# A change to a kernel

A Trainium2 kernel in raw Bass. Each change is traced through the code before it is run; then its result is given, and at the end why.

## The inputs

From the reference program:

~~~python
D_MODEL = 1024
BATCH = 1
SEQ = 1024
DEPTH = 2
DEC_BATCH = 8
DEC_SEQ = 1
PAST_LEN = 8192
PAGE_SIZE = 128
CONV_W = 4
D_RG = D_MODEL
RG_HEADS = 8
RG_BW = D_RG // RG_HEADS
RG_C = 8.0
D_ML = D_MODEL
ML_HEADS = 4
ML_DH = D_ML // ML_HEADS
D_RET = D_MODEL
RET_HEADS = 4
RET_DH = D_RET // RET_HEADS
N_BRANCH = 3
CHUNK = 128
ROPE_BASE = 10000.0
EPS = 1e-6
IN_SPLITS = (D_RG, D_RG, D_ML, D_ML, D_RET, D_RET, D_RET, D_RET, N_BRANCH * D_MODEL)
D_IN = 2 * D_RG + 2 * D_ML + 4 * D_RET + N_BRANCH * D_MODEL
kernel_name = 'hybrid_rglru_mlstm_retention_step'
~~~

The reference program's inputs, by name, type and shape:

~~~text
x_prompt: float32 [1, 1024, 1024]
x_sample: float32 [8, 1, 1024]
c_prompt: float32 [1, 1024]
c_sample: float32 [8, 1024]
state_rg_h: float32 [2, 8, 1024]
state_rg_conv: float32 [2, 8, 3, 1024]
state_ml_C: float32 [2, 8, 4, 256, 256]
state_ml_n: float32 [2, 8, 4, 256]
state_ml_m: float32 [2, 8, 4]
state_ml_conv: float32 [2, 8, 3, 1024]
state_ret_S: float32 [2, 8, 4, 256, 256]
w_ada: float32 [2, 1024, 3072]
b_ada: float32 [2, 3072]
norm_pre: float32 [2, 1024]
norm_post: float32 [2, 1024]
w_in: float32 [2, 1024, 11264]
rg_conv_w: float32 [2, 4, 1024]
rg_conv_b: float32 [2, 1024]
rg_w_a: float32 [2, 8, 128, 128]
rg_b_a: float32 [2, 1024]
rg_w_x: float32 [2, 8, 128, 128]
rg_b_x: float32 [2, 1024]
rg_lambda: float32 [2, 1024]
ml_conv_w: float32 [2, 4, 1024]
ml_conv_b: float32 [2, 1024]
ml_w_q: float32 [2, 4, 256, 256]
ml_w_k: float32 [2, 4, 256, 256]
ml_w_v: float32 [2, 4, 256, 256]
ml_w_if: float32 [2, 3072, 8]
ml_b_if: float32 [2, 8]
ml_skip: float32 [2, 1024]
ml_gn: float32 [2, 1024]
ret_gn: float32 [2, 1024]
w_out: float32 [2, 1024, 1024]
~~~

## The kernel

This version passes the check below. Parts that the changes do not touch are left out, as marked.

~~~python
from contextlib import ExitStack
import numpy as np
import concourse.bass as bass
from concourse import mybir
F32 = mybir.dt.float32
F32R = mybir.dt.float32r
ACT = mybir.ActivationFunctionType
ALU = mybir.AluOpType
P = 128
DEPTH, D, SEQ, NB = 2, 1024, 1024, 8
T = SEQ + NB
KT = D // P
NG, GW = 3, T // 3
HEADS, DH, CONV = 4, 256, 4
CH, NC = 128, SEQ // 128
EPS = 1e-6
# ... lines 17 to 24 stand in the diff
_o = 0
for _n, _w in (("b_ada", 24), ("norm_pre", 8), ("norm_post", 8), ("rg_conv_w", 32), ("rg_conv_b", 8),
# ... lines 27 to 31 left out
CR, CD = 8, 64
DMA_CREDIT = ("xsp0", "xsp1", "cs_st0", "cs_st1", "st_out")
N_PROJ = 3 * (NIN + NOUT)
# ... lines 35 to 46 left out
def build(nc, io):
    with ExitStack() as ctx:
        def sb(name, shape, dt=F32):
            return ctx.enter_context(nc.sbuf_tensor(name, shape, dt))
# ... lines 51 to 57 left out
        uH = sb("uH", [P, KT, T], F32R)
        uL = sb("uL", [P, KT, T], F32R)
        xm = sb("xm", [P, KT, T])
        wraw = [sb(f"wraw{s}", [P, KT * P]) for s in range(2)]
        wH = [sb(f"wH{s}", [P, KT, P], F32R) for s in range(2)]
        wL = [sb(f"wL{s}", [P, KT, P], F32R) for s in range(2)]
# ... lines 64 to 71 stand in the diff
        nsp = sb("nsp", [P, 2, KT])
        rcs = sb("rcs", [P, KT, 3, NB])
        mcs = sb("mcs", [P, KT, 3, NB])
        rcsn = sb("rcsn", [P, KT, 3, NB])
        mcsn = sb("mcsn", [P, KT, 3, NB])
# ... lines 77 to 83 left out
        mc = sb("mc", [4, 10])
        mcols = sb("mcols", [4, 3, NC])
        exr = sb("exr", [4, 4, NB])
        smx = sb("smx", [4, 4, NB])
# ... lines 88 to 91 left out
        fj = [sb(f"fj{s}", [P, 2, HCOL]) for s in range(2)]
# ... lines 93 to 95 left out
        sm = sb("sm", [P, 64])
# ... lines 97 to 99 left out
        W_SIZE = 15720
        work = sb("work", [P, W_SIZE])
# ... lines 102 to 107 stand in the diff
        xt = [wv(T * (5 + i), T) for i in range(2)]
        wt = [wv(12000 + 1536 * i, 1536).rearrange("p (m j i) -> p m j i", m=3, j=2) for i in range(2)]
        xj = [wv(1036 * i, 1035) for i in range(2)]
# ... lines 111 to 118 stand in the diff
        qt = wv(0, 2 * T).rearrange("p (a t) -> p a t", a=2)
        kt = wv(2 * T, 2 * T).rearrange("p (a t) -> p a t", a=2)
        vt = wv(4 * T, 2 * T).rearrange("p (a t) -> p a t", a=2)
        tg = [wv((6 + i) * T, T) for i in range(3)]
# ... lines 123 to 135 left out
        hn = wv(B1 + 2053, 257)
        wqk = wv(B1, 1024).rearrange("p (m i j) -> p m i j", m=2, i=2)
        rtmp = [wv(B1 + T * i, T) for i in range(2)]
# ... lines 139 to 157 stand in the diff
                eng.sem_inc(S[n], CD if n in DMA_CREDIT else CR)
        def settle(eng):
            eng.sem_inc(S["settled"], 1)
        def pcol(name, i, n=1):
# ... lines 162 to 169 stand in the diff
        def load_state(sp, n8, b):
            sp.wait_ge(S[f"cs_st{b % 2}"], CD + 64 * n8 + 16 * (b // 2))
            settle(sp)
            sp.wait_ge(S["hs_mm"], CR + 8 * n8 + b - 1)
            settle(sp)
            sp.dma_start(cst[b % 2][:, :, :], io["st_in"][n8, :, b]).then_inc(S[f"cs_in{b % 2}"], 16)
        @block.sync
        def _(sp):
            open_balance(sp, "sp")
            for dst, name in ((ident, "ident"), (ones, "ones"), (mask, "mask"), (rcol, "rcol"),
                              (cT, "cT")):
                sp.dma_start(dst[:], io[name]).then_inc(S["const_in"], 16)
            sp.dma_start(dret[:, :, :], io["dret"]).then_inc(S["const_in"], 16)
# ... lines 183 to 190 stand in the diff
                    sp.dma_start(dst[:], io[name][l]).then_inc(S["par_in"], 16)
                sp.dma_start(io["xkeep"], xm[:, :, :]).then_inc(S["spill"], 16)
                for h in range(HEADS):
                    sp.wait_ge(S["ab_mm"], CR + 4 * l + h - 1)
                    sp.dma_start(wt[h % 2].rearrange("p m j i -> p (m j i)"), io["wqkvT"][l, h]).then_inc(S[f"wt_in{h % 2}"], 16)
                with sp.Fori(0, KT // 2) as i:
                    for s in range(2):
                        j = 2 * i + s
                        sp.wait_ge(S["evac"], CR + evs(l, XML0 + j, 2))
# ... lines 200 to 216 stand in the diff
                sp.dma_start(io["p_conv"][l], pcn[:, :, :, :]).then_inc(S["out_st"], 16)
                for ml in (False, True):
                    with sp.Fori(0, HEADS) as h:
# ... lines 220 to 222 left out
                        if ml:
                            sp.wait_ge(S["br_done"], CR + n8)
                            sp.wait_ge(S["xsp0"], CD + 128 * (l + 1))
                            sp.wait_ge(S["xsp1"], CD + 128 * (l + 1))
# ... lines 227 to 246 left out
                for k in range(KT):
# ... lines 248 to 252 left out
                    sp.dma_start(xt[k % 2], io["xkeep"][:, k, :]).then_inc(S[f"xt_in{k % 2}"], 16)
                sp.wait_ge(S["out_st"], 96 * (l + 1))
                sp.wait_ge(S["st_out"], CD + 48 * 8 * (l + 1))
                for s in range(2):
                    sp.wait_ge(S[f"cs_st{s}"], CD + 64 * 8 * (l + 1))
                sp.sem_inc(S["sdone"], 1)
            sp.wait_ge(S["ldone"], CR + DEPTH)
            for k in range(KT):
                sp.dma_start(io["y"][k], xm[:, k, :]).then_inc(S["x_in"], 16)
            sp.wait_ge(S["x_in"], 48 * KT)
# ... lines 263 to 274 stand in the diff
                    pool.tensor_scalar(wH[s][:, :, :], raw, 1.0, 1.0, ALU.mult, ALU.mult).then_inc(S["hi_done"], 1)
                    pool.wait_ge(S["hi_done"], CR + t + 1)
# ... lines 277 to 286 stand in the diff
            def proj_group(l, t, s, g, hi=uH, lo=uL, bank=None, lag=3):
                if g == 0:
                    pe.wait_ge(S["split"], CR + l * NT + t + 1)
                pe.wait_ge(S["evac"], CR + evs(l, t, g) - lag)
                for k in range(KT):
                    for n, (w, x) in enumerate(((wH, hi), (wL, hi), (wH, lo))):
                        mm = pe.matmul(psum[:, g if bank is None else bank, 0:GW], w[s][:, k, :], x[:, k, g * GW:(g + 1) * GW],
                                       start=(k == 0 and n == 0), stop=(k == KT - 1 and n == 2))
                mm.then_inc(S["mm"], 1)
# ... lines 296 to 331 stand in the diff
                            c = (m // 2) * 16 + i * 8
                            mm = pe.matmul(psum[:, TK, c:c + 8], wt[h % 2][:, m, jj, i * P:(i + 1) * P],
                                           wif[:, 8 * m + 2 * h + jj, :], start=(n in (0, 4)), stop=(n in (3, 5)))
                    mm.then_inc(S["ab_mm"], 1)
# ... lines 336 to 354 stand in the diff
                        for m in range(3):
                            proj(l, RG0 + 6 * i + 3 * s + m, (3 * s + m) % 2)
# ... lines 357 to 359 left out
                        if s == 0:
                            pe.wait_ge(S["rows_in"], CR + l + 1)
# ... lines 362 to 382 left out
                def stage_a(n8, c, ml):
                    cs = slice(c * CH, (c + 1) * CH)
# ... lines 385 to 398 left out
                def stage_b(n8, c, ml):
                    cs, e = slice(c * CH, (c + 1) * CH), 257 if ml else 256
# ... lines 401 to 440 left out
                    mm.then_inc(S["red_mm"], 1)
                def chunks(l, h, n8, t0, ml):
# ... lines 443 to 449 stand in the diff
                        if slot == 0 and ml:
                            for d in range(2):
# ... lines 452 to 457 left out
                        if slot >= NC:
                            if slot == NC:
                                pe.wait_ge(S["kv_out"], CR + 8 * n8 + NC)
                            sample_sum(n8, slot - NC)
                settle(pe)
                with pe.Fori(0, HEADS) as h:
                    n8 = 8 * l + h
# ... lines 465 to 471 stand in the diff
                    chunks(l, h, n8, t0 + 6, False)
                settle(pe)
                with pe.Fori(0, HEADS) as h:
                    n8 = 8 * l + 4 + h
                    t0 = ML0 + 4 * h
                    pe.wait_ge(S["selh"], CR + 4 * l + h + 1)
                    pe.wait_ge(S["ht_done"], CR + 8 * n8)
                    pe.wait_ge(S["red_out"], CR + n8)
# ... lines 480 to 486 stand in the diff
                    for n in range(12):
                        m, a, g = n // 6, (n // 3) % 2, n % 3
# ... lines 489 to 492 left out
                        mm.then_inc(S["qk_mm"], 1)
# ... lines 494 to 509 left out
                with pe.Fori(0, KT // 2) as i:
                    for s in range(2):
                        proj(l, OUT0 + 2 * i + s, s)
                    for s in range(2):
                        pe.wait_ge(S["osq"], CR + KT * l + 2 * i + s + 1)
                        for g in range(NG):
                            mm = pe.matmul(psum[:, ST + g, 0:GW], ones[:, :], tok(sq[s], g), start=False, stop=True,
                                           skip_group_check=True)
                        mm.then_inc(S["osq_used"], 1)
        @block.scalar
        def _(act):
            open_balance(act, "act")
            def activate(*args, **kw):
                made = act.activation(*args, **kw)
                act.drain()
                return made
            def evacuate(l, t, dst, func=ACT.Copy, scale=1.0, groups=(0, 1, 2)):
                for g in groups:
# ... lines 528 to 552 stand in the diff
                    activate(tmp_n[k % 2][:, 0:SEQ], tmp_n[k % 2][:, 0:SEQ], ACT.Identity, bias=ada[:, k, 0:1],
                                   scale=s1[:, k, 0:1])
                    activate(uH[:, k, :], tmp_n[k % 2], ACT.Copy).then_inc(S["uH_ready"], 1)
                act.wait_ge(S["fold_zero"], CR + l + 1)
                for h in range(HEADS):
                    act.wait_ge(S["ab_mm"], CR + 4 * l + h + 1)
                    src = psum[:, TK, 0:32].rearrange("p (a i c) -> p a i c", a=2, i=2)
                    activate(fold[:, :, 2 * h:2 * h + 2, 0:4], src[:, :, :, 0:4], ACT.Copy)
                    activate(fold[:, :, 2 * h:2 * h + 2, 32:36], src[:, :, :, 4:8], ACT.Copy).then_inc(S["ab_out"], 1)
                act.wait_ge(S["xj_pad"], CR + l + 1)
                with act.Fori(0, KT // 2) as i:
                    for s in range(2):
                        n = KT * l + 2 * i + s
                        act.wait_ge(S["gp_done"], CR + n - 1)
                        act.wait_ge(S[f"xsp{s}"], CD + 32 * (4 * l + i))
                        evacuate(l, XML0 + 2 * i + s, xj[s][:, 3:3 + T])
# ... lines 569 to 582 stand in the diff
                        n = KT * l + j
                        t = RG0 + 3 * j
# ... lines 585 to 589 left out
                        activate(rg["sz"], rg["z"], ACT.Sigmoid).then_inc(S["rg_sig"], 1)
                        for g in range(NG):
                            act.wait_ge(S["rg_mm"], CR + 3 * n + g + 1)
# ... lines 593 to 598 left out
                        activate(rg["r"], rg["a"], ACT.Square).then_inc(S["rg_sq2"], 1)
                        act.wait_ge(S["rg_fac"], CR + n + 1)
                        activate(rg["t"], rg["r"], ACT.Sqrt, scale=1.0).then_inc(S["rg_sqrt"], 1)
                for a in range(2):
                    act.wait_ge(S["tr_mm"], CR + 2 * l + a + 1)
# ... lines 604 to 609 stand in the diff
                    q, cs = n // 3, slice((n % 3) * GW, (n % 3 + 1) * GW)
                    if n == 0:
                        act.wait_ge(S["br_done"], CR + n8)
                    if n >= 3:
# ... lines 614 to 621 stand in the diff
                        if slot < NC:
                            b = slot
                            act.wait_ge(S["kv_mm"], CR + 8 * n8 + slot + 1)
# ... lines 625 to 635 stand in the diff
                            act.wait_ge(S["h_ready"], CR + 8 * n8 + c)
# ... lines 637 to 644 stand in the diff
                    n8 = 8 * l + h
                    t0 = RET0 + 10 * h
                    act.wait_ge(S["ps_mm"], CR + 8 * n8)
                    act.wait_ge(S["rg_y"], CR + KT * (l + 1))
                    for a in range(2):
                        evacuate(l, t0 + a, qt[:, a, :])
                    for a in range(2):
                        evacuate(l, t0 + 2 + a, kt[:, a, :], scale=DH ** -0.5)
# ... lines 653 to 659 stand in the diff
                with act.Fori(0, HEADS) as h:
                    n8 = 8 * l + 4 + h
# ... lines 662 to 668 stand in the diff
                        dst = (qt, kt)[n // 6][:, (n // 3) % 2, :]
                        activate(tok(dst, n % 3), psum[:, TK + n % 4, 0:GW], ACT.Copy,
                                       scale=(1.0, DH ** -0.5)[n // 6]).then_inc(S["qk_ev"], 1)
                    act.wait_ge(S["vs_mm"], CR + 4 * l + h + 1)
                    activate(qs[:, 2, :, :].rearrange("p a b -> p (a b)"), psum[:, PS, 0:16], ACT.Copy).then_inc(S["vs_out"], 1)
# ... lines 674 to 696 left out
        def _(dve):
# ... lines 698 to 704 left out
            tt, ts, stt_, cp, rec, scan, memset, bn_stats, bn_aggr, nop = map(fenced, (
# ... lines 706 to 713 left out
            def conv(x, y, name, j, state, new, pout):
# ... lines 715 to 717 left out
                for tap in (2, 1, 0):
                    stt_(y[:, 0:SEQ], x[:, tap:tap + SEQ], pcol(w, tap * KT + j), y[:, 0:SEQ], ALU.mult, ALU.add)
                    stt_(y[:, SEQ:T].unsqueeze(1), state[:, bass.ds(j, 1), tap, :], pcol(w, tap * KT + j),
                         y[:, SEQ:T].unsqueeze(1), ALU.mult, ALU.add)
                cp(new[:, bass.ds(j, 1), 0:2, :], state[:, bass.ds(j, 1), 1:3, :])
# ... lines 723 to 732 stand in the diff
                memset(fold, 0.0).then_inc(S["fold_zero"], 1)
                lam = pcol("rg_lambda", 0, KT)
                stt_(sm[:, 16:24], lam, -1.0, lam, ALU.mult, ALU.max).then_inc(S["lam_abs"], 1)
                dve.wait_ge(S["lam_exp"], CR + l + 1)
# ... lines 737 to 743 left out
                ts(nsp[:, 0, :], sm[:, 48:56], -RG_C, None, ALU.mult)
                ts(nsp[:, 1, :], sm[:, 48:56], RG_C, None, ALU.mult)
                dve.wait_ge(S["sq_used"], CR + KT * (l + 1))
# ... lines 747 to 753 stand in the diff
                tt(gpo[:, :, :], ada[:, 2 * KT:, :], pcol("norm_post", 0, KT).unsqueeze(2).to_broadcast([P, KT, 10]),
                   ALU.mult).then_inc(S["ada_ready"], 1)
                def low(k):
                    dve.wait_ge(S["uH_ready"], CR + 2 * KT * l + k + 1)
                    tt(uL[:, k, :], tmp_n[k % 2], uH[:, k, :].bitcast(F32), ALU.subtract).then_inc(S["plane_ready"], 1)
                for k in range(KT):
# ... lines 760 to 762 left out
                    tt(t_[:, SEQ:T], t_[:, SEQ:T], ada[:, k, 1:9], ALU.add).then_inc(S["tmp_ready"], 1)
# ... lines 764 to 771 left out
                with dve.Fori(0, KT // 2) as i:
                    for s in range(2):
                        j = 2 * i + s
                        n = KT * l + j
                        dve.wait_ge(S["gp_done"], CR + n - 1)
                        dve.wait_ge(S[f"xsp{s}"], CD + 32 * (4 * l + i))
                        cp(fj[s][:, :, :].unsqueeze(2), fold[:, :, bass.ds(j, 1), :])
                        dve.wait_ge(S["evac"], CR + evs(l, XML0 + j, 2))
                        conv(xj[s], yj[s], "ml", j, mcs, mcsn, 1).then_inc(S["conv_done"], 1)
                        dve.wait_ge(S["sig_done"], CR + n + 1)
# ... lines 782 to 790 stand in the diff
                ts(R[3], R[2], 2.0, None, ALU.add)
                rec(R[3], R[3])
                tt(R[3], R[2], R[3], ALU.mult)
# ... lines 794 to 796 left out
                cs = [slice(c * CH, (c + 1) * CH) for c in range(NC)]
# ... lines 798 to 809 left out
                tt(exr[:, 0, :], mc[:, 0:NC], R[9][:, CH - 1:SEQ:CH], ALU.subtract)
                tt(smx[:, 0, :], R[6][:, SEQ:T], mm0[:, :], ALU.add)
                tt(smx[:, 1, :], smx[:, 0, :], R0[:, SEQ:T], ALU.max)
# ... lines 813 to 820 stand in the diff
                        j = 2 * i + s
                        n = KT * l + j
                        dve.wait_ge(S["evac"], CR + evs(l, RG0 + 3 * j, 2))
                        dve.wait_ge(S["rg_mm"], CR + 3 * n)
# ... lines 825 to 838 left out
                def chunks(l, h, n8, t0, ml):
                    e = 257 if ml else 256
                    for slot in range(NC + 2):
                        if slot < NC:
                            sample_value(n8, slot)
                        if slot < NC:
                            c = slot
                            dve.wait_ge(S["kv_out"], CR + 8 * n8 + c + 1)
                            dve.wait_ge(S["ps_mm"], CR + 8 * n8 + c - 1)
# ... lines 848 to 851 left out
                            ts(vw[c % 2][:, 0:e], vtok[c % 2][:, 0:e], w, None, ALU.mult).then_inc(S["vw_done"], 1)
                            dve.wait_ge(S["st_mm"], CR + 8 * n8 + c + 1)
                            if ml:
                                tt(sd[c % 2], psum[:, ST, 0:CH], dm[:, c * CH:(c + 1) * CH], ALU.mult).then_inc(S["sd_done"], 1)
# ... lines 856 to 861 stand in the diff
                            dec = bc[:, bass.ds(h, 1), 0, c] if ml else rcol[:, bass.ds(8 + h, 1)]
# ... lines 863 to 869 left out
                            dve.wait_ge(S["ht_mm"], CR + 8 * n8 + c)
                            tt(hn[:, 0:e], inter[:, 0:e], psum[:, PN1, 0:e], ALU.add).then_inc(S["h_ready"], 1)
# ... lines 872 to 878 left out
                            ts(sm[:, 12:13], sm[:, 7:8], sm[:, 11:12] if ml else EPS, None, ALU.add).then_inc(S["var_ready"], 1)
                        if slot >= 2:
                            c = slot - 2
                            dve.wait_ge(S["ht_mm"], CR + 8 * n8 + c + 1)
                            for a in range(2):
# ... lines 884 to 886 left out
                                    o = stt_(dst, src, pcol("ml_gn", 2 * h + a), xc2[:, a, c * CH:(c + 1) * CH], ALU.mult, ALU.add)
# ... lines 888 to 900 stand in the diff
                            sample_norm(l, h, n8, ml)
                def gate_mul(l, n8, t0, n):
                    cs = slice((n % 3) * GW, (n % 3 + 1) * GW)
                    dve.wait_ge(S["evac"], CR + evs(l, t0 + n // 3, n % 3))
                    x = tg[n // 6][:, cs]
                    tt(x, x, tg[2][:, cs], ALU.mult).then_inc(S["g_mul"], 1)
# ... lines 907 to 955 left out
                with dve.Fori(0, HEADS) as h:
                    n8 = 8 * l + h
                    t0 = RET0 + 10 * h
                    dve.wait_ge(S["rope_in"], 16 * (l + 1))
                    dve.wait_ge(S["st_out"], CD + 48 * n8)
                    for q, x in ((1, qt), (3, kt)):
                        dve.wait_ge(S["evac"], CR + evs(l, t0 + q, 2))
# ... lines 963 to 969 left out
                    cp(qs[:, 1, :, :], kt[:, :, SEQ:T])
                    dve.wait_ge(S["evac"], CR + evs(l, t0 + 5, 2))
# ... lines 972 to 978 stand in the diff
                settle(dve)
                with dve.Fori(0, HEADS) as h:
                    n8 = 8 * l + 4 + h
                    hh = 4 * l + h
                    t0 = ML0 + 4 * h
                    cp(selh[:, :], ident[0:4, bass.ds(h, 1)].to_broadcast([4, P])).then_inc(S["selh"], 1)
                    dve.wait_ge(S["dm_mm"], CR + hh + 1)
# ... lines 986 to 1002 left out
                    tt(qs[:, 2, :, :], qs[:, 2, :, :], w8, ALU.mult)
# ... lines 1004 to 1010 stand in the diff
                for k in range(KT):
                    dve.wait_ge(S["uH_ready"], CR + 2 * KT * l + KT + k + 1)
                    tt(uL[:, k, :], xm[:, k, :], uH[:, k, :].bitcast(F32), ALU.subtract).then_inc(S["plane_ready"], 1)
                dve.wait_ge(S["osq_used"], CR + KT * (l + 1))
                ts(rs.rearrange("p (g t) -> p g t", g=NG), psum[:, ST:ST + NG, 0:GW], 1.0 / D, EPS, ALU.mult, ALU.add).then_inc(S["ors_var"], 1)
# ... lines 1016 to 1025 left out
_OUTS = {
# ... lines 1027 to 1031 left out
_SCRATCH = {"xkeep": (P, KT, T), "xml_d": (KT, P, T), "xc_d": (KT, P, T)}
# ... lines 1033 to 1052 left out
def layouts(a):
    c = np.ascontiguousarray
# ... lines 1055 to 1061 stand in the diff
    o["xp"] = c(a["x_prompt"][0].T.reshape(KT, P, SEQ))
    o["xs"] = c(a["x_sample"][:, 0].T.reshape(KT, P, NB))
    cT = np.zeros((P, KT, 10), np.float32)
    cT[:, :, 0] = a["c_prompt"][0].reshape(KT, P).T
# ... lines 1066 to 1071 stand in the diff
    bif[:, 0:4, 0], bif[:, 32:36, 0] = a["ml_b_if"][:, 0:4], a["ml_b_if"][:, 4:8]
    o["bif"] = bif
# ... lines 1074 to 1087 left out
def kernel(**inputs):
# ... lines 1089 to 1092 left out
    io = {n: nc.dram_tensor("in_" + n, x.shape, mybir.dt.from_np(x.dtype), kind="ExternalInput").ap() for n, x in arrays.items()}
    io |= {n: nc.dram_tensor("out_" + n, s, F32, kind="ExternalOutput").ap() for n, s in _OUTS.items()}
    io |= {n: nc.dram_tensor("tmp_" + n, s, F32, kind="Internal").ap() for n, s in _SCRATCH.items()}
# ... lines 1096 to 1112 left out
~~~

## The check

Each version is built for the chip and then run in the instruction-level simulator with its race detector on. The run must end, and the outputs must be finite and agree with the reference within bounds. A version can fail by a data race, a semaphore race, a deadlock, NaN or inf, wrong values, a read of memory that it has not written, or a refusal by the build. The simulator fills memory that was never written with NaN and refuses most reads of bytes that still belong to an earlier tile. The race detector takes semaphore waits and drains, with what follows from them, as order. Queue order serves between TensorE's matmuls and transposes, except in the row-tile case below; on another engine it does not order a compute instruction's write after an earlier compute instruction's read, whatever the distance. It also counts as data races, when nothing orders them, two engines on one PSUM bank and 32-partition quadrant, reads included; two matmuls from different row tiles of one tiling mode into one bank and quadrant; and two Pool instructions in which different Q7 cores both read or both write the same 16 partitions, the cores being counted from each operand's start partition. A wait on an engine's compute instruction covers its earlier compute instructions. Most reads of SBUF or PSUM bytes last written under another tensor's name are refused, padding included.

## Change 1, to the kernel above

~~~diff
--- before.py
+++ after.py
@@ -17,8 +17,8 @@
 RG_C = 8.0
 PAST = 8192
 NADA, NIN, NOUT = 3 * KT, 11 * KT, KT
-NT = NADA + NIN + NOUT
-XML0, RG0, RET0, ML0, OUT0 = 24, 32, 56, 96, 112
+NT = NIN + NOUT
+XML0, RG0, RET0, ML0, OUT0 = 0, 8, 32, 72, 88
 HCOL = 36
 LOG1P_TERMS = [1.0 / n for n in (15, 13, 11, 9, 7, 5, 3)]
 PAR = {}
@@ -64,8 +64,6 @@
         par = sb("par", [P, NPAR])
         wif = sb("wif", [P, 24, 8])
         cT = sb("cT", [P, KT, 10])
-        cH = sb("cH", [P, KT, 10], F32R)
-        cL = sb("cL", [P, KT, 10], F32R)
         ada = sb("ada", [P, NADA, 10])
         s1 = sb("s1", [P, KT, 10])
         gpo = sb("gpo", [P, KT, 10])
@@ -102,6 +100,8 @@
         def wv(off, n):
             assert off + n <= W_SIZE
             return work[:, off:off + n]
+        wada = [wv(o, KT * P) for o in (0, T, 7 * T, 8 * T, 9 * T)] + [wraw[0][:, :]]
+        NWA = len(wada)
         tmp_n = [wv(T * i, T) for i in range(2)]
         sq = [wv(T * (2 + i), T) for i in range(2)]
         rs = wv(T * 4, T)
@@ -111,8 +111,9 @@
         yj = [wv(2072 + T * i, T) for i in range(2)]
         sg = [wv(2072 + T * (2 + i), T) for i in range(2)]
         fold = wv(11000, 576).rearrange("p (m k c) -> p m k c", m=2, k=KT)
-        row = [work[0:4, T * i:T * i + T] for i in range(12)]
-        stk = wv(T * 12, SEQ)
+        ROW0 = 1036 + 9 * T
+        row = [work[0:4, ROW0 + T * i:ROW0 + T * i + T] for i in range(3)] + [xm[0:4, k, :] for k in range(1, KT)]
+        stk = wv(ROW0 + 3 * T, SEQ)
         rgx = wv(0, 1035)
         rg = {n: wv(1036 + T * i, T) for i, n in enumerate(("xc", "r", "i", "a", "t", "z", "sz", "sg", "h"))}
         rgw = [wv(14500 + 256 * i, 256).rearrange("p (m j) -> p m j", m=2) for i in range(2)]
@@ -139,19 +140,19 @@
         psum = ctx.enter_context(nc.psum_tensor("psum", [P, 8, 512], F32))
         TK, ST, PN1, PN2, PS = 3, 4, 5, 6, 7
         own = {
-            "pe": "mm sq_used ab_mm gp_done tr_mm bc_mm rg_mm kv_mm st_mm num_mm ps_mm ht_mm qk_mm dm_mm vs_mm "
+            "pe": "mm ada_mm sq_used ab_mm gp_done tr_mm bc_mm rg_mm kv_mm st_mm num_mm ps_mm ht_mm qk_mm dm_mm vs_mm "
                   "vb_mm hs_mm red_mm osq_used",
-            "act": "evac cH_done ada_out sqr rs_sqrt uH_ready wif_ready ab_out sig_done rows_in row_exp lam_exp "
+            "act": "evac ada_out sqr rs_sqrt uH_ready wif_ready ab_out sig_done rows_in row_exp lam_exp "
                    "tr_out exr_exp bc_out rg_sig rg_ev rg_sq2 rg_sqrt kv_out in_done qk_ev vs_out "
                    "dm_exp cs_dec sq_done red_sqrt osq ors_sqrt",
-            "dve": "cL_done ada_ready rs_var tmp_ready plane_ready zeroed xj_pad conv_done xc_ready row_abs lam_abs "
+            "dve": "ada_ready rs_var tmp_ready plane_ready zeroed xj_pad conv_done xc_ready row_abs lam_abs "
                    "stk_ready rg_xc rg_fac rg_y rope_done stt vw_done sd_done h_ready var_ready hn_ready ht_done "
                    "fold_zero g_mul br_done selh dm_arg dm_done dg_done cs_new red_in red_out ors_var xnew ldone",
             "pool": "hi_done split",
             "sp": "xsp0 xsp1 cs_st0 cs_st1 st_out sdone",
         }
         S = {n: sem(n) for names in own.values() for n in names.split()}
-        for n in "settled const_in x_in par_in wraw0 wraw1 wt_in0 wt_in1 rgw_in0 rgw_in1 rope_in ml_in cs_in0 cs_in1 xt_in0 xt_in1 spill out_st".split():
+        for n in "settled ada_in0 ada_in1 ada_in2 ada_in3 ada_in4 ada_in5 const_in x_in par_in wraw0 wraw1 wt_in0 wt_in1 rgw_in0 rgw_in1 rope_in ml_in cs_in0 cs_in1 xt_in0 xt_in1 spill out_st".split():
             S[n] = sem(n)
         def open_balance(eng, who):
             for n in own[who].split():
@@ -162,8 +163,10 @@
             return par[:, bass.ds(PAR[name][0] + i, n)]
         def tok(ap, g):
             return ap[:, g * GW:(g + 1) * GW]
+        def gate_bank(n):
+            return n if n < 3 else n % 2
         def evs(l, t, g):
-            return l * N_PROJ + 3 * (t - NADA) + g + 1
+            return l * N_PROJ + 3 * t + g + 1
         def mms(l, t, g):
             return (l * NT + t) * 3 + g + 1
         block = ctx.enter_context(nc.Block())
@@ -183,8 +186,15 @@
             for k in range(KT):
                 sp.dma_start(xm[:, k, 0:SEQ], io["xp"][k]).then_inc(S["x_in"], 16)
                 sp.dma_start(xm[:, k, SEQ:T], io["xs"][k]).then_inc(S["x_in"], 16)
-            sp.wait_ge(S["x_in"], 32 * KT)
             with sp.Fori(0, DEPTH) as l:
+                sp.wait_ge(S["mm"], CR + 3 * NT * l)
+                settle(sp)
+                with sp.Fori(0, NADA // NWA) as i:
+                    for s in range(NWA):
+                        sp.wait_ge(S["ada_mm"], CR + NADA * l + NWA * i + s - 5)
+                        settle(sp)
+                        sp.dma_start(wada[s], io["wada"][NADA * l + NWA * i + s]).then_inc(S[f"ada_in{s}"], 16)
+                sp.wait_ge(S["x_in"], 32 * KT)
                 sp.wait_ge(S["ldone"], CR + l)
                 for dst, name in ((par, "par"), (wif, "wif"), (rcs, "rcs"), (mcs, "mcs"), (rh0, "rh0"),
                                   (mn0, "mn0"), (mm0, "mm0"), (bifp, "bif")):
@@ -200,17 +210,16 @@
                         sp.dma_start(io["xml_d"][j], xj[s][:, 3:3 + T]).then_inc(S[f"xsp{s}"], 16)
                         sp.wait_ge(S["xc_ready"], CR + KT * l + j + 1)
                         sp.dma_start(io["xc_d"][j], yj[s]).then_inc(S[f"xsp{s}"], 16)
-                sp.wait_ge(S["stk_ready"], CR + l + 1)
-                settle(sp)
-                sp.dma_start(io["p_m"][l], mc[:, NC:NC + 1]).then_inc(S["out_st"], 16)
-                sp.dma_start(io["s_m"][l], smx[:, 1, :]).then_inc(S["out_st"], 16)
-                sp.dma_start(io["s_mconv"][l], mcsn[:, :, :, :]).then_inc(S["out_st"], 16)
                 with sp.Fori(0, KT // 2) as i:
                     for s in range(2):
                         j = 2 * i + s
                         sp.wait_ge(S["rg_mm"], CR + 3 * (KT * l + j - 1))
                         sp.dma_start(rgw[s].rearrange("p m j -> p (m j)"), io["rgw"][l, j]).then_inc(S[f"rgw_in{s}"], 16)
                 sp.wait_ge(S["rg_y"], CR + KT * l + KT)
+                settle(sp)
+                sp.dma_start(io["p_m"][l], mc[:, NC:NC + 1]).then_inc(S["out_st"], 16)
+                sp.dma_start(io["s_m"][l], smx[:, 1, :]).then_inc(S["out_st"], 16)
+                sp.dma_start(io["s_mconv"][l], mcsn[:, :, :, :]).then_inc(S["out_st"], 16)
                 sp.dma_start(rope[:, :, :], io["rope"]).then_inc(S["rope_in"], 16)
                 sp.dma_start(io["rg_h"][l], rhn[:, :, :]).then_inc(S["out_st"], 16)
                 sp.dma_start(io["s_rconv"][l], rcsn[:, :, :, :]).then_inc(S["out_st"], 16)
@@ -263,12 +272,10 @@
         @block.gpsimd
         def _(pool):
             open_balance(pool, "pool")
-            for s in range(2):
-                pool.dma_start(wraw[s][:, :], io["wall"][s]).then_inc(S[f"wraw{s}"], 16)
-            def split_pair(i, more):
+            def split_pair(l, i, more):
                 for s in range(2):
-                    t = 2 * i + s
-                    pool.wait_ge(S[f"wraw{s}"], 16 * i + 16)
+                    t = NT * l + 2 * i + s
+                    pool.wait_ge(S[f"wraw{s}"], 16 * (NT // 2 * l + i) + 16)
                     pool.wait_ge(S["mm"], CR + 3 * t - 3)
                     raw = wraw[s][:, :].rearrange("p (k m) -> p k m", k=KT)
                     settle(pool)
@@ -277,10 +284,16 @@
                     pool.tensor_tensor(wL[s][:, :, :], raw, wH[s][:, :, :].bitcast(F32), ALU.subtract).then_inc(S["split"], 1)
                     if more:
                         pool.wait_ge(S["split"], CR + t + 1)
+                        settle(pool)
                         pool.dma_start(wraw[s][:, :], io["wall"][t + 2]).then_inc(S[f"wraw{s}"], 16)
-            with pool.Fori(0, DEPTH * NT // 2 - 1) as i:
-                split_pair(i, True)
-            split_pair(DEPTH * NT // 2 - 1, False)
+            with pool.Fori(0, DEPTH) as l:
+                pool.wait_ge(S["ada_mm"], CR + NADA * (l + 1))
+                settle(pool)
+                for s in range(2):
+                    pool.dma_start(wraw[s][:, :], io["wall"][NT * l + s]).then_inc(S[f"wraw{s}"], 16)
+                with pool.Fori(0, NT // 2 - 1) as i:
+                    split_pair(l, i, True)
+                split_pair(l, NT // 2 - 1, False)
         @block.tensor
         def _(pe):
             open_balance(pe, "pe")
@@ -296,36 +309,42 @@
             def proj(l, t, s, lag=3):
                 for g in range(NG):
                     proj_group(l, t, s, g, lag=lag)
+            def proj_rising(l, t, first):
+                pe.wait_ge(S["split"], CR + l * NT + t + 1)
+                pe.wait_ge(S["evac"], CR + evs(l, t, 0) - 1)
+                for k in range(KT):
+                    pe.wait_ge(S["plane_ready"], CR + first + k + 1)
+                    for g in range(NG):
+                        for n, (w, x) in enumerate(((wH, uH), (wL, uH), (wH, uL))):
+                            mm = pe.matmul(psum[:, g, 0:GW], w[0][:, k, :], x[:, k, g * GW:(g + 1) * GW],
+                                           start=(k == 0 and n == 0), stop=(k == KT - 1 and n == 2))
+                        if k == KT - 1:
+                            mm.then_inc(S["mm"], 1)
             def gate_group(l, t0, n):
-                proj_group(l, t0 + n // 3, (n // 3) % 2, n % 3, bank=n % 2, lag=2)
+                proj_group(l, t0 + n // 3, (n // 3) % 2, n % 3, bank=gate_bank(n), lag=3 if n == 2 else 2)
             pe.wait_ge(S["const_in"], 96)
-            pe.wait_ge(S["cL_done"], CR + 1)
             pe.wait_ge(S["zeroed"], CR + 1)
             settle(pe)
             with pe.Fori(0, DEPTH) as l:
+                with pe.Fori(0, NADA // NWA) as i:
+                    pe.wait_ge(S["ada_out"], CR + NADA // NWA * l + i)
+                    for s in range(NWA):
+                        pe.wait_ge(S[f"ada_in{s}"], 16 * (NADA // NWA * l + i) + 16)
+                        for k in range(KT):
+                            mm = pe.matmul(psum[:, TK, 10 * s:10 * s + 10], wada[s][:, k * P:(k + 1) * P], cT[:, k, :],
+                                           start=(k == 0), stop=(k == KT - 1))
+                        mm.then_inc(S["ada_mm"], 1)
                 for k in range(KT):
                     pe.wait_ge(S["sqr"], CR + KT * l + k + 1)
                     for g in range(NG):
                         mm = pe.matmul(psum[:, g, 0:GW], ones[:, :], tok(sq[k % 2], g), start=(k == 0), stop=(k == KT - 1))
                     mm.then_inc(S["sq_used"], 1)
-                settle(pe)
-                with pe.Fori(0, NADA // 2) as i:
-                    for s in range(2):
-                        pe.wait_ge(S["split"], CR + l * NT + 2 * i + s + 1)
-                        if s == 0:
-                            pe.wait_ge(S["ada_out"], CR + NADA // 2 * l + i)
-                        for k in range(KT):
-                            for n, (w, x) in enumerate(((wH, cH), (wL, cH), (wH, cL))):
-                                mm = pe.matmul(psum[:, TK, 10 * s:10 * s + 10], w[s][:, k, :], x[:, k, :],
-                                               start=(k == 0 and n == 0), stop=(k == KT - 1 and n == 2))
-                            if k in (2, 5, 7):
-                                mm.then_inc(S["mm"], 1)
                 pe.wait_ge(S["wif_ready"], CR + l + 1)
                 for h in range(HEADS):
                     pe.wait_ge(S[f"wt_in{h % 2}"], 32 * l + 16 * (h // 2) + 16)
                     pe.wait_ge(S["ab_out"], CR + 4 * l + h)
                     if h == 0:
-                        pe.wait_ge(S["ada_out"], CR + NADA // 2 * (l + 1))
+                        pe.wait_ge(S["ada_out"], CR + NADA // NWA * (l + 1))
                     for i in range(2):
                         for n in range(6):
                             m, jj = n // 2, n % 2
@@ -336,19 +355,23 @@
                 for g in range(NG):
                     pe.matmul(psum[0:HCOL, ST + g, 0:GW], zf[:, :], ones[:, 0:1].to_broadcast([P, GW]), start=True,
                               stop=False, skip_group_check=True)
-                pe.wait_ge(S["plane_ready"], CR + 2 * KT * l + KT)
+                def gate_sums(n, s):
+                    pe.wait_ge(S["xc_ready"], CR + n + 1)
+                    for g in range(NG):
+                        pe.matmul(psum[0:HCOL, ST + g, 0:GW], fj[s][:, 0, :], tok(yj[s], g), start=False, stop=False,
+                                  skip_group_check=True)
+                        mm = pe.matmul(psum[0:HCOL, ST + g, 0:GW], fj[s][:, 1, :], xj[s][:, 3 + g * GW:3 + (g + 1) * GW],
+                                       start=False, stop=True, skip_group_check=True)
+                    mm.then_inc(S["gp_done"], 1)
+                proj_rising(l, XML0, 2 * KT * l)
                 settle(pe)
-                with pe.Fori(0, KT // 2) as i:
+                with pe.Fori(0, KT // 2 - 1) as i:
                     for s in range(2):
-                        proj(l, XML0 + 2 * i + s, s)
-                    for s in range(2):
-                        pe.wait_ge(S["xc_ready"], CR + KT * l + 2 * i + s + 1)
-                        for g in range(NG):
-                            pe.matmul(psum[0:HCOL, ST + g, 0:GW], fj[s][:, 0, :], tok(yj[s], g), start=False, stop=False,
-                                      skip_group_check=True)
-                            mm = pe.matmul(psum[0:HCOL, ST + g, 0:GW], fj[s][:, 1, :], xj[s][:, 3 + g * GW:3 + (g + 1) * GW],
-                                           start=False, stop=True, skip_group_check=True)
-                        mm.then_inc(S["gp_done"], 1)
+                        proj(l, XML0 + 2 * i + s + 1, 1 - s)
+                        gate_sums(KT * l + 2 * i + s, s)
+                proj(l, XML0 + KT - 1, 1)
+                gate_sums(KT * l + KT - 2, 0)
+                gate_sums(KT * l + KT - 1, 1)
                 settle(pe)
                 with pe.Fori(0, KT // 2) as i:
                     for s in range(2):
@@ -443,7 +466,8 @@
                     for slot in range(NC + 2):
                         if slot < NC:
                             stage_a(n8, slot, ml)
-                        gate_group(l, t0, slot + 2)
+                        if slot <= NC:
+                            gate_group(l, t0, slot + 3)
                         if 1 <= slot <= NC:
                             stage_b(n8, slot - 1, ml)
                             sample_query(n8, slot - 1)
@@ -465,7 +489,7 @@
                     t0 = RET0 + 10 * h
                     for m in range(6):
                         proj(l, t0 + m, m % 2, lag=2 if m == 0 else 3)
-                    for n in range(2):
+                    for n in range(3):
                         gate_group(l, t0 + 6, n)
                     pe.wait_ge(S["rope_done"], CR + n8 + 1)
                     pe.wait_ge(S["evac"], CR + evs(l, t0 + 5, 2))
@@ -480,7 +504,7 @@
                     for a in range(2):
                         mm = pe.matmul(psum[:, TK + a, 0:512], selh[:, :], nmrow[:, 512 * a:512 * a + 512], start=True, stop=True)
                     mm.then_inc(S["dm_mm"], 1)
-                    for n in range(2):
+                    for n in range(3):
                         gate_group(l, t0, n)
                     pe.wait_ge(S["ml_in"], 96 * (4 * l + h) + 96)
                     pe.wait_ge(S["dm_arg"], CR + 4 * l + h + 1)
@@ -528,25 +552,25 @@
                     act.wait_ge(S["mm"], CR + mms(l, t, g))
                     activate(dst[:, g * GW:(g + 1) * GW], psum[:, g, 0:GW], func, scale=scale).then_inc(S["evac"], 1)
             act.wait_ge(S["const_in"], 96)
-            activate(cH[:, :, :], cT[:, :, :], ACT.Copy).then_inc(S["cH_done"], 1)
-            act.wait_ge(S["x_in"], 32 * KT)
             with act.Fori(0, DEPTH) as l:
+                with act.Fori(0, NADA // NWA) as i:
+                    act.wait_ge(S["ada_mm"], CR + NADA * l + NWA * i + NWA)
+                    settle(act)
+                    activate(ada[:, bass.ds(NWA * i, NWA), :], psum[:, TK, 0:10 * NWA].rearrange("p (a c) -> p a c", a=NWA),
+                                   ACT.Copy).then_inc(S["ada_out"], 1)
+                act.wait_ge(S["x_in"], 32 * KT)
+                for k in range(KT):
+                    act.wait_ge(S["xnew"], CR + KT * l + k + 1 - KT)
+                    act.wait_ge(S["sq_used"], CR + KT * l + k - 1)
+                    activate(sq[k % 2], xm[:, k, :], ACT.Square).then_inc(S["sqr"], 1)
                 act.wait_ge(S["ldone"], CR + l)
                 act.wait_ge(S["sdone"], CR + l)
-                for k in range(KT):
-                    act.wait_ge(S["sq_used"], CR + KT * l + k - 1)
-                    activate(sq[k % 2], xm[:, k, :], ACT.Square).then_inc(S["sqr"], 1)
                 act.wait_ge(S["par_in"], 128 * (l + 1))
                 activate(wif[:, 8:16, :], wif[:, 8:16, :], ACT.Copy, scale=DH ** -0.5).then_inc(S["wif_ready"], 1)
                 act.wait_ge(S["lam_abs"], CR + l + 1)
                 activate(sm[:, 16:24], sm[:, 16:24], ACT.Exp, scale=-1.0).then_inc(S["lam_exp"], 1)
                 act.wait_ge(S["rs_var"], CR + l + 1)
                 activate(rs, rs, ACT.Sqrt).then_inc(S["rs_sqrt"], 1)
-                with act.Fori(0, NADA // 2) as i:
-                    act.wait_ge(S["mm"], CR + mms(l, 2 * i + 1, 2))
-                    settle(act)
-                    activate(ada[:, bass.ds(2 * i, 2), :], psum[:, TK, 0:20].rearrange("p (a c) -> p a c", a=2),
-                                   ACT.Copy).then_inc(S["ada_out"], 1)
                 act.wait_ge(S["ada_ready"], CR + l + 1)
                 for k in range(KT):
                     act.wait_ge(S["tmp_ready"], CR + KT * l + k + 1)
@@ -569,14 +593,12 @@
                         act.wait_ge(S["conv_done"], CR + n + 1)
                         activate(sg[s], yj[s], ACT.Sigmoid).then_inc(S["sig_done"], 1)
                 act.wait_ge(S["gp_done"], CR + KT * (l + 1))
-                for s in range(2):
-                    act.wait_ge(S[f"xsp{s}"], CD + 128 * (l + 1))
-                activate(work[0:HCOL, 0:T].rearrange("p (g t) -> p g t", g=NG), psum[0:HCOL, ST:ST + NG, 0:GW],
+                activate(work[0:HCOL, ROW0:ROW0 + T].rearrange("p (g t) -> p g t", g=NG), psum[0:HCOL, ST:ST + NG, 0:GW],
                                ACT.Identity, bias=bifp[:, 0:1]).then_inc(S["rows_in"], 1)
                 act.wait_ge(S["row_abs"], CR + l + 1)
                 activate(row[2], row[2], ACT.Exp, scale=-1.0).then_inc(S["row_exp"], 1)
-                act.wait_ge(S["stk_ready"], CR + l + 1)
-                activate(exr[:, :, :], exr[:, :, :], ACT.Exp).then_inc(S["exr_exp"], 1)
+                for s in range(2):
+                    act.wait_ge(S[f"xsp{s}"], CD + 128 * (l + 1))
                 with act.Fori(0, KT // 2) as i:
                     for s in range(2):
                         j = 2 * i + s
@@ -604,6 +626,8 @@
                     src = psum[:, TK, 0:512].rearrange("p (c q x) -> p c q x", c=4, q=4)
                     activate(ucol[:, 4 * a:4 * a + 4, 0, :], src[:, :, 0, 0:4], ACT.Copy)
                     activate(ucol[:, 4 * a:4 * a + 4, 1:4, :], src[:, :, 1:4, 0:4], ACT.Exp).then_inc(S["tr_out"], 1)
+                act.wait_ge(S["stk_ready"], CR + l + 1)
+                activate(exr[:, :, :], exr[:, :, :], ACT.Exp).then_inc(S["exr_exp"], 1)
                 act.wait_ge(S["bc_mm"], CR + l + 1)
                 activate(bc[:, :, :, :].rearrange("p h a b -> p (h a b)"), psum[:, PN1, 0:128], ACT.Copy).then_inc(S["bc_out"], 1)
                 def gate_out(l, n8, t0, n):
@@ -614,8 +638,8 @@
                         act.wait_ge(S["g_mul"], CR + 12 * n8 + n - 2)
                     act.wait_ge(S["mm"], CR + mms(l, t0 + q, n % 3))
                     if q % 2 == 0:
-                        activate(tg[q // 2][:, cs], psum[:, n % 2, 0:GW], ACT.Copy)
-                    activate(tg[2][:, cs], psum[:, n % 2, 0:GW], ACT.Sigmoid).then_inc(S["evac"], 1)
+                        activate(tg[q // 2][:, cs], psum[:, gate_bank(n), 0:GW], ACT.Copy)
+                    activate(tg[2][:, cs], psum[:, gate_bank(n), 0:GW], ACT.Sigmoid).then_inc(S["evac"], 1)
                 def chunks(l, h, n8, t0, ml):
                     e = 257 if ml else 256
                     for slot in range(NC + 2):
@@ -625,11 +649,16 @@
                             act.wait_ge(S["ps_mm"], CR + 8 * n8 + slot - 1)
                             activate(ktok[slot % 2], psum[:, TK, 0:256], ACT.Copy)
                             activate(vtok[slot % 2][:, 0:256], psum[:, TK, 256:512], ACT.Copy).then_inc(S["kv_out"], 1)
+                        if slot >= 2:
+                            act.wait_ge(S["var_ready"], CR + 8 * n8 + slot - 1)
+                            activate(sm[:, 13:14], sm[:, 12:13], ACT.Sqrt).then_inc(S["sq_done"], 1)
+                        if slot < NC:
                             act.wait_ge(S[f"cs_in{b % 2}"], 64 * n8 + 16 * (b // 2) + 16)
                             settle(act)
                             sc = bc[:, bass.ds(h, 1), 1, b] if ml else rcol[:, bass.ds(12 + h, 1)]
                             activate(cst[b % 2][:, :, :], cst[b % 2][:, :, :], ACT.Copy, scale=sc).then_inc(S["cs_dec"], 1)
-                        gate_out(l, n8, t0, slot + 2)
+                        if slot <= NC:
+                            gate_out(l, n8, t0, slot + 3)
                         if 1 <= slot <= NC:
                             c = slot - 1
                             act.wait_ge(S["num_mm"], CR + 8 * n8 + c + 1)
@@ -637,8 +666,6 @@
                             sc = ucol[:, c, 1, bass.ds(h, 1)] if ml else rcol[:, bass.ds(h, 1)]
                             settle(act)
                             activate(inter[:, 0:e], psum[:, PN2, 0:e], ACT.Copy, scale=sc).then_inc(S["in_done"], 1)
-                            act.wait_ge(S["var_ready"], CR + 8 * n8 + c + 1)
-                            activate(sm[:, 13:14], sm[:, 12:13], ACT.Sqrt).then_inc(S["sq_done"], 1)
                     act.wait_ge(S["red_out"], CR + n8 + 1)
                     activate(sm2[:, 3, 8:16], sm2[:, 3, 0:8], ACT.Sqrt).then_inc(S["red_sqrt"], 1)
                 with act.Fori(0, HEADS) as h:
@@ -653,7 +680,7 @@
                     act.wait_ge(S["br_done"], CR + n8)
                     for a in range(2):
                         evacuate(l, t0 + 4 + a, vt[:, a, :])
-                    for n in range(2):
+                    for n in range(3):
                         gate_out(l, n8, t0 + 6, n)
                     act.wait_ge(S["rope_done"], CR + n8 + 1)
                     chunks(l, h, n8, t0 + 6, False)
@@ -662,7 +689,7 @@
                     t0 = ML0 + 4 * h
                     act.wait_ge(S["dm_arg"], CR + 4 * l + h + 1)
                     activate(dm, dm, ACT.Exp).then_inc(S["dm_exp"], 1)
-                    for n in range(2):
+                    for n in range(3):
                         gate_out(l, n8, t0, n)
                     for n in range(12):
                         act.wait_ge(S["qk_mm"], CR + 12 * (4 * l + h) + n + 1)
@@ -723,10 +750,7 @@
                 cp(new[:, bass.ds(j, 1), 2, :], x[:, 3 + SEQ:3 + T].unsqueeze(1))
                 return cp(pcn[:, pout, bass.ds(j, 1), :], x[:, SEQ:SEQ + 3].unsqueeze(1))
             memset(zf[:, :], 0.0)
-            memset(mc[:, 0:1], 0.0)
-            memset(work[0:P, 0:1], 0.0).then_inc(S["zeroed"], 1)
-            dve.wait_ge(S["cH_done"], CR + 1)
-            tt(cL[:, :, :], cT[:, :, :], cH[:, :, :].bitcast(F32), ALU.subtract).then_inc(S["cL_done"], 1)
+            memset(mc[:, 0:1], 0.0).then_inc(S["zeroed"], 1)
             with dve.Fori(0, DEPTH) as l:
                 dve.wait_ge(S["sdone"], CR + l)
                 dve.wait_ge(S["par_in"], 128 * (l + 1))
@@ -747,7 +771,7 @@
                 ts(rs.rearrange("p (g t) -> p g t", g=NG), psum[:, 0:NG, 0:GW], 1.0 / D, EPS, ALU.mult, ALU.add).then_inc(S["rs_var"], 1)
                 dve.wait_ge(S["rs_sqrt"], CR + l + 1)
                 rec(rs, rs)
-                dve.wait_ge(S["ada_out"], CR + NADA // 2 * (l + 1))
+                dve.wait_ge(S["ada_out"], CR + NADA // NWA * (l + 1))
                 tt(ada[:, :, :], ada[:, :, :], pcol("b_ada", 0, NADA).unsqueeze(2).to_broadcast([P, NADA, 10]), ALU.add)
                 stt_(s1[:, :, :], ada[:, KT:2 * KT, :], 1.0, pcol("norm_pre", 0, KT).unsqueeze(2).to_broadcast([P, KT, 10]),
                      ALU.add, ALU.mult)
@@ -782,9 +806,10 @@
                         tt(yj[s], yj[s], sg[s], ALU.mult).then_inc(S["xc_ready"], 1)
                 dve.wait_ge(S["rows_in"], CR + l + 1)
                 R = row
-                R0 = work[0:4, 0:T]
+                R0 = row[0]
+                dve.wait_ge(S["spill"], 16 * (l + 1))
                 memset(stk, 0.0)
-                cp(R[1], work[32:36, 0:T])
+                cp(R[1], work[32:36, ROW0:ROW0 + T])
                 stt_(R[2], R[1], -1.0, R[1], ALU.mult, ALU.max).then_inc(S["row_abs"], 1)
                 ts(R[6], R[1], 0.0, None, ALU.min)
                 dve.wait_ge(S["row_exp"], CR + l + 1)
@@ -813,8 +838,9 @@
                 tt(exr[:, 1, :], smx[:, 0, :], smx[:, 1, :], ALU.subtract)
                 tt(exr[:, 2, :], R0[:, SEQ:T], smx[:, 1, :], ALU.subtract)
                 ts(exr[:, 3, :], smx[:, 1, :], -1.0, None, ALU.mult).then_inc(S["stk_ready"], 1)
+                for s in range(2):
+                    dve.wait_ge(S[f"xsp{s}"], CD + 128 * (l + 1))
                 memset(rgx[:, 0:3], 0.0)
-                dve.wait_ge(S["spill"], 16 * (l + 1))
                 settle(dve)
                 with dve.Fori(0, KT // 2) as i:
                     for s in range(2):
@@ -856,6 +882,10 @@
                             else:
                                 tt(sd[c % 2].unsqueeze(1), psum[:, ST, 0:CH].unsqueeze(1), dret[:, bass.ds(h, 1), :],
                                    ALU.mult).then_inc(S["sd_done"], 1)
+                        if slot >= 2:
+                            dve.wait_ge(S["sq_done"], CR + 8 * n8 + slot - 1)
+                            rec(sm[:, 14:15], sm[:, 13:14])
+                            ts(hn[:, 0:256], hn[:, 0:256], sm[:, 6:7], sm[:, 14:15], ALU.subtract, ALU.mult).then_inc(S["hn_ready"], 1)
                         if 1 <= slot <= NC:
                             c = slot - 1
                             dve.wait_ge(S["ps_mm"], CR + 8 * n8 + c + 1)
@@ -888,13 +918,10 @@
                                 else:
                                     o = ts(dst, src, pcol("ret_gn", 2 * h + a), None, ALU.mult)
                             o.then_inc(S["ht_done"], 1)
-                        gate_mul(l, n8, t0, slot + 2)
+                        if slot <= NC:
+                            gate_mul(l, n8, t0, slot + 3)
                         if slot < NC:
                             sample_update(n8, slot)
-                        if 1 <= slot <= NC:
-                            dve.wait_ge(S["sq_done"], CR + 8 * n8 + slot)
-                            rec(sm[:, 14:15], sm[:, 13:14])
-                            ts(hn[:, 0:256], hn[:, 0:256], sm[:, 6:7], sm[:, 14:15], ALU.subtract, ALU.mult).then_inc(S["hn_ready"], 1)
                         if slot == NC:
                             sample_heads(l, h, n8, ml)
                         if slot == NC + 1:
@@ -972,7 +999,7 @@
                     cp(qs[:, 2, :, :], vt[:, :, SEQ:T])
                     memset(st, 0.0).then_inc(S["stt"], 1)
                     nop().then_inc(S["rope_done"], 1)
-                    for n in range(2):
+                    for n in range(3):
                         gate_mul(l, n8, t0 + 6, n)
                     chunks(l, h, n8, t0 + 6, False)
                     merge(l, h, n8)
@@ -1004,7 +1031,7 @@
                     tt(mnn[:, :, :], mnn[:, :, :], nn3, ALU.add)
                     tt(nn3, mnn[:, :, :], qs[:, 0, :, :], ALU.mult)
                     nop().then_inc(S["rope_done"], 1)
-                    for n in range(2):
+                    for n in range(3):
                         gate_mul(l, n8, t0, n)
                     chunks(l, h, n8, t0, True)
                     merge(l, h, n8)
@@ -1055,7 +1082,7 @@
     chan = lambda x: c(np.moveaxis(x.reshape(x.shape[:-1] + (KT, P)), -1, 1))
     tiles = lambda w: w.reshape(DEPTH, KT, P, -1, P).transpose(0, 3, 2, 1, 4)
     win = tiles(a["w_in"])[:, weight_order()]
-    wall = np.concatenate([tiles(a["w_ada"]), win, tiles(a["w_out"])], 1).reshape(DEPTH * NT, P, KT * P)
+    wall = np.concatenate([win, tiles(a["w_out"])], 1).reshape(DEPTH * NT, P, KT * P)
     b_ada = a["b_ada"].reshape(DEPTH, NADA, P).transpose(0, 2, 1)
     par = np.concatenate([b_ada if n == "b_ada" else chan(a[n]).reshape(DEPTH, P, -1) for n in PAR], 2)
     o = dict(tables())
@@ -1066,6 +1093,7 @@
     cT[:, :, 1:9] = a["c_sample"].reshape(NB, KT, P).transpose(2, 1, 0)
     o["cT"] = cT
     o["wall"] = c(wall)
+    o["wada"] = c(tiles(a["w_ada"]).reshape(DEPTH * NADA, P, KT * P))
     o["par"] = c(par)
     o["wif"] = c(a["ml_w_if"].reshape(DEPTH, 24, P, 8).transpose(0, 2, 1, 3))
     bif = np.zeros((DEPTH, HCOL, 1), np.float32)
~~~

### Trace

1. Hunks in order.
- NT becomes 96; tile bases become 0, 8, 32, 72, 88.
- cH/cL are gone. `wada` has six slots: work offsets 0, T, 7T, 8T, 9T and `wraw[0]`.
- Rows go to `ROW0` = 10324 and `xm[0:4, 1..7]`; `stk` goes to 13420.
- New semaphores are `ada_mm` and `ada_in0..5`. `gate_bank` and `evs` change.
- SP gains an ada load loop, and the m/conv stores move after `rg_y`. Pool loops per layer.
- PE gains plain fp32 ada matmuls, `proj_rising`, and gate sums one tile behind.
- Gate groups run one ahead (three before the chunks, bank 2 for group 2).
- ACT moves the ada copy, the squares, the exr Exp and the chunk Sqrt. DVE moves the hn normalisation to the next slot.
- The host splits out `wada`.

2. Tile counts. NIN + NOUT = 88 + 8 = 96 and N_PROJ = 288, so `l * N_PROJ + 3 * t + g + 1` and `mms` both count from zero per layer. Host order is win then w_out, so OUT0 = 88 matches.

3. Ada slots. SP waits `ada_mm >= CR + 24l + 6i + s - 5`. For l=0, i=1, s=0 that is CR+1, the end of slot 0's first use. For i=3, s=5 it is CR+18, slot 5's third use. For i=0, s=0 it is 3, below the opening CR = 8. Each `ada_in{s}` has one DMA in flight, and PE waits 16(4l+i)+16: 16 first, 128 last.

4. Can the DMA hit live work bytes? Slots cover 0..1024, 1032..2056 and 7224..10312. Squares (2T, 3T), `rs` (4T), `xt` (5T, 6T) and `fold` (11000) stay clear. In layer 1 SP first waits `mm >= CR + 288`, after its own `st_out` and `cs_st` waits. The last mm needs the OUT planes, which follow the merges. Whether the hidden tail code touches 0..2T cannot be read. `tmp_n` is next written by DVE after `ada_out`, which follows `ada_mm`. The old write to `work[0:P, 0:1]`, which would have raced with slot 0, is removed.

5. Slot 5 is `wraw[0]`. Pool reloads it only after `ada_mm >= CR + 24(l+1)`. In the other direction, the layer 1 ada DMA follows all 288 mm, each behind its split. Loads per slot per layer are 1 + 47 = 48, and the wait is 16(48l+i)+16. The last load is wall[96l + 95]. `3t - 3` is still the end of tile t-2.

6. PE ada operands: F32 weights in SBUF, F32 cT, output 10 columns at 10s in bank 3. Groups run one after another, so a later start clears bits and leaves data. ACT copies 60 columns as 6 by 10. PE's next trip waits `ada_out` CR+4l+i. cT is covered by const_in 96, which is six DMAs.

7. ACT squares now precede `ldone`. For l=1, k=0 `xnew` must reach CR+1. DVE's xnew follows `osq_used` CR+8, so PE has finished with sq. For l=0 the bound is CR-7 = 1. ACT's ada write follows DVE's old ada reads, which precede all of the layer's projections. uH writes follow layer 1's `ada_mm`, and PE queued those matmuls after OUT.

8. `proj_rising`: banks 0..2 each hold one open group, interleaved over k; separate banks keep their written bits separate. Waiting `evs(l,0,0) - 1` covers all prior evacuations, and `plane_ready` follows DVE's rs read of the same banks. w[0] is tile 0. The loop then takes tiles 1,2 / 3,4 / 5,6 in slots 1,0, and finally tile 7 in slot 1.

9. Could the late gate sums deadlock? ACT evacuates tile n after gp_done CR+n-1. PE proj 3 needs tile 2 evacuated, hence gp_done CR+1, and sums 0 was issued before proj 2's successor. Tile 7 needs sums 5, done in the last loop trip. No cycle.

10. Rows. ACT writes 10324..11356, above xj/yj/sg (end 6200), so its xsp wait can move. Fold reads end before gp_done; wt reads end before XML. Row 2 ends at 13420, stk at 14444, and rgw begins at 14500. rg h ends at exactly 10324. Rows 3..9 in xm come after DVE's `spill` wait. The list has ten rows, and the printed maximum is R[9]; hidden lines decide whether 10 or 11 is named.

11. ACT may now run RG while DVE does rows. Its writes lie in 0..10324, behind both xsp waits and gp_done. DVE has its own xsp waits before `memset(rgx[:, 0:3])`, and ACT's rgx bytes start beyond those columns. rgw DMAs may start before stk_ready, but overlap neither stk nor live wt.

12. exr Exp comes after tr_out. PE's bc must then follow tr; that order is in left-out lines, though ACT's waits of tr_mm and then bc_mm agree with it. The moved stores read mc, smx and mcsn, all finished before rg_y; out_st still totals 96 per layer.

13. Gate banks. n = 0..5 give 0, 1, 2, 1, 0, 1. Group 2 with lag 3 sees the prior tile's g=2 evacuated. Group 3 with lag 2 needs group 1. Group 4 waits on group 2, and its bank 0 was released at group 0. Next RET tile g=0 with lag 2 covers group 10, g=1 covers 11. Slots 0..8 give 3..11, twelve in all on PE, ACT and DVE. OUT g=0 with lag 3 alone covers only group 9, but its planes rest on the merges, after gate_mul 11 waited for evac.

14. ACT `n >= 3` waits g_mul n-2; at n=3 that is CR+12n8+1, which DVE gives before its chunks. Hidden sample matmuls could share bank 2, but ML's top waits on ht_done and red_out precede group 2.

15. Chunk pipeline. Slot 1: DVE gives var_ready 1 after in_done 1. Slot 2: ACT does kv 3, then Sqrt 1; DVE does sd 3, waits sq_done 1, gives hn_ready 1, and only then waits ht_mm 1 before writing hn again. Slot 9: sq_done 8, hn_ready 8, ht_mm 8. The sm[6] and sm[12] columns are rewritten only after hn is done. PE's transpose must sit in slot c+2; those lines are hidden, but DVE consumes ht_mm in that slot. Hidden sample helpers running between the statistics and the normalisation could touch hn or sm; nothing printed does.

16. Forecast: no printed line shows a fault. The riskiest new access is the layer 1 ada DMA into work offsets 0 and T, closed by `sp.wait_ge(S["mm"], CR + 3 * NT * l)` as far as the printed lines reach. Next are the rows in xm, closed by the spill wait. Residual doubt is in the hidden tail, the row indices and the sample helpers. A pass is expected.

Verdict before the run: it passes the check (chance of passing: 77 in 100).

### Result

The version passed the check.

## Why change 1 passed

A near version failed with a data race:

~~~text
RaceCondition: Single-core race (core 0)
WRITE(work) without proper synchronization with prior op WRITE(work) which is DVE instruction #3, but this WRITE is only synchronized with DVE instructions through #0. The current op is SDMA packets on HWDGE queue of SP (qSPDynamicHW) engines 0,1,2,3,4,5,6,7,8,9,10,11,12,13,14,15 (#22 on engine 0).
Prior Instruction I-6256 : DVE Memset out=[dt.float32@work_set:[[15720, 128], [1, 1]]] mode=Const constant=0  update:S[zeroed]++1
[cut]
~~~

From that version to this one:

~~~diff
--- before.py
+++ after.py
@@ -751,6 +751,5 @@
                 return cp(pcn[:, pout, bass.ds(j, 1), :], x[:, SEQ:SEQ + 3].unsqueeze(1))
             memset(zf[:, :], 0.0)
-            memset(mc[:, 0:1], 0.0)
-            memset(work[0:P, 0:1], 0.0).then_inc(S["zeroed"], 1)
+            memset(mc[:, 0:1], 0.0).then_inc(S["zeroed"], 1)
             with dve.Fori(0, DEPTH) as l:
                 dve.wait_ge(S["sdone"], CR + l)
~~~

Most easily broken is the very first load. In layer 0, `sp.wait_ge(S["mm"], CR + 3 * NT * l)` asks for CR and the first `ada_mm` wait for CR - 5 = 3, so opening balances satisfy both. Nothing has made SP wait for a DVE instruction when it issues `sp.dma_start(wada[s], ...)` into `work` from offset 0.

The near version still had `memset(work[0:P, 0:1], 0.0).then_inc(S["zeroed"], 1)`. Its message names that pair: a DVE Memset on a `work` pattern of 128 partitions by one element, updating `zeroed`, against an SP HWDGE write ordered only through DVE instruction #0. PE waits for `zeroed`; SP does not. This version drops that write and puts the increment on `memset(mc[:, 0:1], 0.0)`, so no start-up DVE write meets the slot.

In the kernel before the change the same memset stood safely: SP made no such load at the start. The deciding rule is the check's: two writes to the same bytes from different engines need a semaphore path between them. The skill page on the architecture agrees that engines run in parallel and synchronise only through semaphores. On a chip, a late memset would zero column 0 of the first weight tile (not run).

Later reuse of slots is held by `ada_mm`, and the layer 1 entry by `mm` at CR + 288.

The trace in hindsight. Step 4 decided it: it noted that the old write to `work[0:P, 0:1]` "would have raced with slot 0" and is removed, which is exactly the near version's pair. The closing ranking put the layer 1 load first, although the run shows the layer 0 load to be the tightest place.

One clause of step 7 is false: DVE's reads of `ada` do not precede all of the layer's projections. `proj_rising` starts once the first plane is ready, while DVE still adds `ada[:, k, 1:9]` for later k. They do precede the end of that first tile, since its last k waits for the last plane, so the ordering that step 7 needs still holds. The recounts hold: 10324 for `ROW0`, 48 loads per slot, banks 0, 1, 2, 1, 0, 1, and 96 for `out_st`.

Steps 4, 7, 10, 11, 12, 13, 14, 15 and 16 leaned on left-out lines: the layer tail, row indices, the `rgx` columns, the `bc` order, the sample helpers and the transpose's place. The pass settles those doubts for the simulator only.

To carry over. When a DMA is moved to the start of a kernel and given scratch that was free before, list every start-up write to those bytes, single-column memsets included. Check that the issuing engine waits on each, since an opening semaphore balance orders nothing on another engine.
